# A change to a kernel

A Trainium2 kernel in raw Bass. Each change is traced through the code before it is run; then its result is given, and at the end why.

## The inputs

From the reference program:

~~~python
D_MODEL = 1024
BATCH = 1
SEQ = 512
DEPTH = 1
N_MEM = 256
D_MIX = D_MODEL
D_A = D_MIX // 4
D_B = D_MIX // 4
D_C = D_MIX // 2
H_A = 4
H_B = 4
H_C = 4
DH_A = D_A // H_A
DH_B = D_B // H_B
DH_C = D_C // H_C
CHUNK = 128
CONV_B = 31
CONV_C = 4
CONV_F = 3
N_XHEADS = 4
DH_X = D_MODEL // N_XHEADS
D_FF = ((8 * D_MODEL // 3 + 255) // 256) * 256
D_IN = 2 * D_A + 2 * D_B + 2 * D_C + 2 * H_C
RMS_EPS = 1e-6
LN_EPS = 1e-5
DEPTH_2 = 2
NSA_HEADS = 8
NSA_KV_GROUPS = 2
NSA_HPG = NSA_HEADS // NSA_KV_GROUPS
NSA_HEAD_DIM = 64
NSA_WIDTH = NSA_HEADS * NSA_HEAD_DIM
NSA_KV_WIDTH = NSA_KV_GROUPS * NSA_HEAD_DIM
NSA_N_KV = 6
CMP_BLOCK = 32
CMP_STRIDE = 16
SEL_BLOCK = 64
SEL_TOP_N = 16
WINDOW = 512
NSA_QBLOCK = 64
POOL_WINDOWS = (2, 4, 8, 16)
POOL_GROUPS = len(POOL_WINDOWS)
POOL_WIDTH = D_MODEL - NSA_WIDTH
POOL_GROUP_DIM = POOL_WIDTH // POOL_GROUPS
A_IN = NSA_WIDTH + NSA_N_KV * NSA_KV_WIDTH + 3 * NSA_HEADS + POOL_WIDTH
GLA_HEADS = 4
GLA_KEY_WIDTH = D_MODEL // 2
def setup_inputs(seed=0):
    out = dict(first_inputs(seed))
    for name, value in second_inputs(seed + 1).items():
        if name != "x":
            out[name + "_2"] = value
    return out
def setup_inputs(seed=0):
    import zlib
    import numpy as np
    out = dict(_drawn_inputs(seed))
    spreads = {}
    factors = {'b_igate': 64.0,
     'ln_a_g': 8.0,
     'ln_a_b': 8.0,
     'conv_b_b': 4.263,
     'gn_b_g': 8.0,
     'gn_b_b': 8.0,
     'conv_c_b': 3.972,
     'hn_c_g': 7.498,
     'skip_c': 8.0,
     'norm_x_g': 8.0,
     'norm_mem_g': 8.0,
     'norm_ffn_g': 4.052,
     'conv_f_b': 5.231,
     'a_cmp_pos_2': 7.066,
     'a_cmp_b1_2': 39.956,
     'c_gate_b_2': 5.258}
    for name, (base, spread) in spreads.items():
        noise = np.random.default_rng([zlib.crc32(name.encode()), seed]).standard_normal(out[name].shape)
        drawn = base * np.exp(spread * noise) if base else spread * noise
        out[name] = __import__('jax').numpy.asarray(drawn.astype(out[name].dtype))
    for name, factor in factors.items():
        out[name] = (out[name] * factor).astype(out[name].dtype)
    return out
~~~

## The kernel

This version passes the check below. Parts that the changes do not touch are left out, as marked.

~~~python
from contextlib import ExitStack
import numpy as np
import concourse.bass as bass
from concourse import mybir
F32 = mybir.dt.float32
F32R = mybir.dt.float32r
BF16 = mybir.dt.bfloat16
ACT = mybir.ActivationFunctionType
ALU = mybir.AluOpType
AX = mybir.AxisListType
P = 128
D = 1024
S = 512
MEM = 256
KC = D // P
TB = S // P
DFF = 2816
FC = DFF // P
HID = 4096
GROUPS = HID // P // KC
CONV_B, CONV_C, CONV_F = 31, 4, 3
RING = 4
TILE = KC * P
RMS_EPS, LN_EPS = 1e-6, 1e-5
ALPHA = 4.0 ** 0.25
N_CMP, CMP_BLOCK, CMP_STRIDE = 31, 32, 16
GLA_CHUNK = 64
NEG = -1e30
GLU_GROUPS = [8, 8, 6]
STAGES = [("mix_in", 17), ("mem_kv", 16), ("mix_out", 8), ("xq", 8), ("xo", 8),
          ("glu0", 24), ("glu1", 24), ("glu2", 20),
          ("nsa_in", 15), ("nsa_out", 8), ("mlp_a", 64), ("gla_in", 25), ("gla_out", 8), ("mlp_b", 64)]
START, END = {}, {}
_at = 0
for _name, _n in STAGES:
    START[_name], END[_name] = _at, _at + _n
    _at += _n
N_TILES = _at
NORMS = ["mix", "mem", "xat", "ffn", "fin", "ln1a", "ln2a", "ln1b", "ln2b"]
LAYER_NORMS = NORMS[5:]
KEPT = ["fin", "ln1a", "ln2a", "ln1b"]
BEFORE_STAGE = {"mix": "mix_in", "xat": "xq", "ffn": "glu0", "fin": "nsa_in", "ln1a": "mlp_a", "ln2a": "gla_in",
                "ln1b": "mlp_b", "ln2b": "mix_in"}
HALF = KC // 2
def chunks_before(name):
    return KC * NORMS.index(name)
PARAMS = [("norm_mix_g", 8), ("norm_x_g", 8), ("norm_mem_g", 8), ("norm_ffn_g", 8), ("final_g", 8),
          ("ln1_g", 16), ("ln1_b", 16), ("ln2_g", 16), ("ln2_b", 16),
          ("conv_b_w", 2 * CONV_B), ("conv_b_b", 2), ("gn_b_g", 2), ("gn_b_b", 2),
# ... lines 50 to 58 stand in the diff
def group_of(b):
    return 2 * BATCHES[b][0] + BATCHES[b][1]
def last_of(group):
    return max(b for b in range(len(BATCHES)) if group_of(b) == group)
def columns(table):
    at, out = 0, {}
    for name, n in table:
        out[name] = (at, n)
        at += n
    return out, at
def tile_of(w, k0, kc, cols):
    out = np.zeros((P, KC, P), np.float32)
    block = w[k0 * P:(k0 + kc) * P, cols]
    out[:, :kc, :block.shape[1]] = block.reshape(kc, P, block.shape[1]).transpose(1, 0, 2)
    return out.reshape(P, TILE)
def chunk(c):
    return slice(c * P, (c + 1) * P)
def weight_stream(i):
    w_in, w_up, w_down = i["w_in"][0], i["w_up"][0], i["w_down"][0]
    a_in, c_in = i["a_w_in_2"][0], i["c_w_in_2"][0]
    tiles = []
    def add(w, cols, k0=0, kc=KC):
        tiles.append(tile_of(w, k0, kc, cols))
    def add_wide(w, width):
        per = TILE // width
        for k0 in range(0, KC, per):
            tiles.append(w[k0 * P:(k0 + per) * P].reshape(per, P, width).transpose(1, 0, 2).reshape(P, TILE))
    gates = np.zeros((D, P), np.float32)
    gates[:, 0:4], gates[:, 32:36] = w_in[:, 2048:2052], w_in[:, 2052:2056]
    add(gates, slice(0, P))
    for c in [8, 9, 10, 11, 6, 7, 4, 5, 12, 13, 14, 15]:
        add(w_in, chunk(c))
    add_wide(w_in[:, 256:512], 256)
    for c in (0, 1):
# ... lines 93 to 111 left out
    add_wide(np.concatenate([a_in[:, 512 + c * P:512 + (c + 1) * P] for c in (3, 5)], axis=1), 256)
    order = np.arange(512).reshape(2, 4, 64).transpose(1, 0, 2).reshape(512)
    q = a_in[:, :512].reshape(D, 2, 4, 64).transpose(0, 2, 1, 3).reshape(D, 512)
# ... lines 115 to 137 left out
    return np.stack(tiles)
def by_feature(v):
    v = np.asarray(v)
    v = v.reshape(-1, v.shape[-1] // P, P)
    return v.transpose(2, 0, 1).reshape(P, -1)
def pack(table, values):
    where, width = columns(table)
    out = np.zeros((P, width), np.float32)
    for name, (at, n) in where.items():
        v = np.asarray(values[name])
        out[:v.shape[0], at:at + n] = v.reshape(v.shape[0], n)
    return out
def params(i):
    col4 = lambda v: v[0][:, None]
    return pack(PARAMS, {
        "norm_mix_g": by_feature(i["norm_mix_g"][0]), "norm_x_g": by_feature(i["norm_x_g"][0]),
        "norm_mem_g": by_feature(i["norm_mem_g"][0]), "norm_ffn_g": by_feature(i["norm_ffn_g"][0]),
        "final_g": by_feature(i["final_g"]),
        "ln1_g": by_feature(i["ln1_g_2"]), "ln1_b": by_feature(i["ln1_b_2"]),
        "ln2_g": by_feature(i["ln2_g_2"]), "ln2_b": by_feature(i["ln2_b_2"]),
        "conv_b_w": by_feature(i["conv_b_w"][0]), "conv_b_b": by_feature(i["conv_b_b"][0]),
        "gn_b_g": by_feature(i["gn_b_g"][0]), "gn_b_b": by_feature(i["gn_b_b"][0]),
        "conv_c_w": by_feature(i["conv_c_w"][0]), "conv_c_b": by_feature(i["conv_c_b"][0]),
        "hn_c_g": by_feature(i["hn_c_g"][0]), "skip_c": by_feature(i["skip_c"][0]),
        "conv_f_w": by_feature(i["conv_f_w"][0]), "conv_f_b": by_feature(i["conv_f_b"][0]),
        "pool_scale": by_feature(i["a_pool_scale_2"][0]),
        "cmp_b1": np.concatenate([i["a_cmp_b1_2"][0].T] * 2),
        "cmp_pos": np.concatenate([i["a_cmp_pos_2"][0].transpose(2, 0, 1).reshape(64, 64)] * 2),
        "gate_b": by_feature(i["c_gate_b_2"][0]), "gla_g": by_feature(i["c_norm_g_2"][0]),
        "b_igate": col4(i["b_igate"]), "b_fgate": col4(i["b_fgate"])})
def block_diagonal(w):
    out = np.zeros((P, w.shape[1], P), np.float32)
    out[:64, :, :64] = w
    out[64:, :, 64:] = w
    return out
def shape_constants():
    r = np.arange(P)
    avg64 = (r[:, None] // 64 == r[None, :] // 64) / 64.0
    row_sel = np.zeros((4, 4, P))
# ... lines 177 to 192 stand in the diff
    cmp01 = np.zeros((P, TB, 32)); cmp_neg = np.zeros((P, TB, 32))
    cmp01[..., :N_CMP] = seen
    cmp_neg[..., :N_CMP] = np.where(seen, 0.0, NEG)
    pool_inv = np.zeros((P, 4, 16))
    for g in range(4):
        pool_inv[:, g] = 1.0 / np.minimum(np.arange(1, 17), 2 ** (g + 1))
    j = np.arange(P) % GLA_CHUNK
    gla01 = j[:, None] <= np.arange(GLA_CHUNK)[None, :]
    return pack(SMALL2, {
        "gate_w2": i["c_gate_w2_2"][0], "pool_w": i["a_pool_w_2"][0].transpose(1, 0, 2).reshape(P, 512),
        "cmp_w2": block_diagonal(i["a_cmp_w2_2"][0].transpose(1, 0, 2)).reshape(P, 256),
        "cmp_neg": cmp_neg.reshape(P, TB * 32), "cmp01": cmp01.reshape(P, TB * 32),
        "keep": np.broadcast_to(np.arange(S) % GLA_CHUNK != 0, (P, S)),
        "gla01": gla01, "pool_inv": pool_inv.reshape(P, 64)})
def memory_map(nc):
    m = {}
    at = 16512
    def place(name, shape, dtype, offset):
        m[name] = nc.alloc_sbuf_tensor_at(name, [P] + shape, dtype, offset=offset, align_bytes=4)[:]
    def region(nbytes):
        nonlocal at
        start = at
        at += nbytes
        return start
    def fill(start, table):
        for name, shape in table:
            place(name, shape, F32, start)
            start += 4 * int(np.prod(shape))
        return start
    ring = region(4 * RING * TILE)
    place("raw", [RING, TILE], F32, ring)
    place("w_hi", [RING, KC, P], F32R, region(4 * RING * TILE))
    place("w_lo", [RING, KC, P], F32R, region(4 * RING * TILE))
    place("h", [KC, S], F32, region(4 * KC * S))
# ... lines 227 to 233 left out
    place("const", [columns(CONSTS)[1]], F32, region(4 * columns(CONSTS)[1]))
    place("par", [columns(PARAMS)[1]], F32, region(4 * columns(PARAMS)[1] + 8))
    place("alpha_b", [32], F32, region(4 * 32))
    place("ident_h", [P], BF16, region(2 * P))
    place("causal_h", [P], BF16, region(2 * P))
    small = region(4 * max(columns(SMALL1)[1], columns(SMALL2)[1]))
    place("small1", [columns(SMALL1)[1]], F32, small)
# ... lines 241 to 246 left out
    e = fill(a, [("xc", [4, S + CONV_C - 1]), ("xconv", [4, S]), ("b_in", [2, S + CONV_B - 1]), ("v_tok", [TB, 256]),
                 ("v_stats", [TB, 6]), ("v_mv", [TB, 2]), ("v_rstd", [TB]), ("g_col", [TB, 4]), ("em_col", [TB, 4]),
                 ("cell_r", [TB]), ("cell_s", [TB])])
    assert e <= end, (e, end)
    fill(x, [("q_c", [S]), ("k_c", [S]), ("v_c", [TB, P + 1]), ("w_c", [TB, S]), ("p_c", [TB, S]), ("cell_tok", [TB, P])])
# ... lines 252 to 254 left out
    place("row_M", [S], F32, arena - 4 * S)
# ... lines 256 to 283 left out
class Program:
    def __init__(self, nc, ctx, dram):
        self.nc, self.ctx, self.dram = nc, ctx, dram
        self.m = memory_map(nc)
        self.acc = ctx.enter_context(nc.psum_tensor("acc", [P, RING, 512], F32))[:]
        self.misc = ctx.enter_context(nc.psum_tensor("misc", [P, 4, 512], F32))[:]
        self.sems = {}
        self.tables = [(self.m["const"], columns(CONSTS)[0]), (self.m["par"], columns(PARAMS)[0]),
                       (self.m["small1"], columns(SMALL1)[0]), (self.m["small2"], columns(SMALL2)[0])]
# ... lines 293 to 297 left out
    def sem(self, name):
        if name not in self.sems:
            self.sems[name] = self.ctx.enter_context(self.nc.semaphore(name))
        return self.sems[name]
    def view(self, name):
        for tensor, where in self.tables:
            if name in where:
                at, n = where[name]
                return tensor[:, at:at + n]
        raise KeyError(name)
    def col(self, name, c, rows=P):
        return self.view(name)[0:rows, c:c + 1]
class Own:
    def __init__(self, engine, sem, base=0):
        self.engine, self.sem, self.base, self.n = engine, sem, base, 0
    def mark(self, instruction):
        instruction.then_inc(self.sem, 1)
        self.n += 1
        return self.n
    def settle(self, n=None):
        self.engine.wait_ge(self.sem, self.base + (self.n if n is None else n))
    def link(self, instruction):
        self.mark(instruction)
        self.settle()
def blk(b, n=P):
    return slice(b * n, (b + 1) * n)
def bf(ap):
    return ap.bitcast(F32)
def tensor_program(pr, pe):
    nc, m, acc, misc, sem = pr.nc, pr.m, pr.acc, pr.misc, pr.sem
    mm, turn = nc.tensor.matmul, nc.tensor.transpose
    ident, ones = pr.view("ident"), pr.view("ones")
# ... lines 330 to 349 left out
    def opening_of(t0, first_tile, hi, lo, high, ready, before, kc=KC, also=None, ready_before=None):
# ... lines 351 to 377 left out
                for i in range(per):
                    k = j * per + i
                    mm(out, hi[:, k, blk(b)], w_hi[:, blk(i, width)], start=k == 0 and first, stop=False)
                    mm(out, hi[:, k, blk(b)], w_lo[:, blk(i, width)], start=False, stop=False)
                    last = mm(out, lo[:, k, blk(b)], w_hi[:, blk(i, width)], start=False,
                              stop=k == KC - 1 and final)
            last.then_inc(sem("tile_done"), 1)
    def stage(name, hi, lo, n, at=0, norm=None):
        if norm:
            opening(START[name], START[name], norm)
        for i in range(3 if norm else 0, n):
            t = START[name] + at + i
            dense(t, t % RING, hi, lo)
    def sum_squares(name, n=S):
        pe.wait_ge(sem("norm_added"), chunks_before(name) + KC)
        mm(pr.norm_banks(name, n)[1], ones, m["sum_sq"][:, 0:n], start=True, stop=True).then_inc(sem("norm_summed"), 1)
    def sum_features(name, part):
        i = LAYER_NORMS.index(name)
        pe.wait_ge(sem("ln_sum"), 2 * i + part + 1)
        mm(misc[:, 0, :], ones, m["sum_h"], start=True, stop=True).then_inc(sem("ln_mean"), 1)
    pe.wait_ge(sem("const_in"), 16)
    sum_squares("mix")
    opening(0, 0, "mix")
    pe.wait_ge(sem("norm_rstd"), 1)
    sum_squares("mem", MEM)
    stage("mix_in", x_hi, x_lo, 10, at=3)
    pe.wait_ge(sem("xconv"), 4)
    pe.wait_ge(sem("rows"), 2)
    for sb in range(TB):
        turn(misc[:, 0, blk(sb, 4)], m["z"][0:4, 0, blk(sb)], ident[0:4, 0:4])
    pe.wait_ge(sem("rows"), 4)
    for sb in range(TB):
        last = turn(misc[:, 0, 16 + 4 * sb:20 + 4 * sb], m["row_em"][0:4, blk(sb)], ident[0:4, 0:4])
    last.then_inc(sem("row_cols"), 1)
# ... lines 412 to 418 stand in the diff
        t = START["mem_kv"] + c
        pe.wait_ge(sem("weights_split"), t + 1)
        pe.wait_ge(sem("tile_out"), t)
        for k in range(KC):
            mm(acc[:, 0, 0:MEM], m["w_hi"][:, t % RING, k], m["mn_hi"][:, k], start=k == 0, stop=False)
            mm(acc[:, 0, 0:MEM], m["w_hi"][:, t % RING, k], m["mn_lo"][:, k], start=False, stop=False)
            last = mm(acc[:, 0, 0:MEM], m["w_lo"][:, t % RING, k], m["mn_hi"][:, k], start=False, stop=k == KC - 1)
        last.then_inc(sem("tile_done"), 1)
    def mem_v(half, j):
        t = START["mem_kv"] + 8 + 4 * half + j
        pe.wait_ge(sem("weights_split"), t + 1)
        if j == 0:
            pe.wait_ge(sem("tile_out"), t)
        w_hi, w_lo = (m[w][:, t % RING].rearrange("p k n -> p (k n)") for w in ("w_hi", "w_lo"))
        for b in range(MEM // P):
            if b and j == 0:
                pe.wait_ge(sem("cell_y"), 3)
            for i in range(2):
                k = 2 * j + i
                mm(acc[:, b], m["mn_hi"][:, k, blk(b)], w_hi[:, blk(i, 512)], start=k == 0, stop=False)
                mm(acc[:, b], m["mn_hi"][:, k, blk(b)], w_lo[:, blk(i, 512)], start=False, stop=False)
                last = mm(acc[:, b], m["mn_lo"][:, k, blk(b)], w_hi[:, blk(i, 512)], start=False, stop=k == KC - 1)
        last.then_inc(sem("tile_done"), 1)
    def conv_mean(c):
        pe.wait_ge(sem("conv_b"), c + 1)
        mm(misc[:, 2 + c], pr.view("avg64"), m["conv_b"][:, c], start=True, stop=True).then_inc(sem("std_mean"), 1)
    def conv_var(c):
        pe.wait_ge(sem("std_sq"), c + 1)
        mm(misc[:, c], pr.view("avg64"), m["sq"][:, c], start=True, stop=True).then_inc(sem("std_var"), 1)
    def gating(c):
# ... lines 449 to 460 stand in the diff
            pe.wait_ge(sem("p_c"), 4 * head)
        mm(acc[:, 3], row_sel[0:4, head], m["row_M"][0:4], start=True, stop=True).then_inc(sem("M_spread"), 1)
        xconv = m["xconv"][:, head]
        mm(misc[:, 0, :], wqkv[:, 0, head], xconv, start=True, stop=True).then_inc(sem("qkv"), 1)
        mm(misc[:, 1, :], wqkv[:, 1, head], xconv, start=True, stop=True).then_inc(sem("qkv"), 1)
        for tb in range(TB):
            at = CONV_C - 1 + tb * P
# ... lines 468 to 478 stand in the diff
        scores(0, misc[:, 0, :], start=True, stop=True).then_inc(sem("scores_c"), 1)
        scores(1, misc[:, 1, 0:3 * P], start=True, stop=False)
        scores(3, misc[:, 1, 3 * P:], start=False, stop=True).then_inc(sem("scores_c"), 1)
        pe.wait_ge(sem("qkv_out"), 3 * head + 3)
        scores(2, acc[:, 2, 0:2 * P], start=True, stop=True).then_inc(sem("scores_c"), 1)
    def cell_out(head):
        if head:
            pe.wait_ge(sem("cell_norm"), head)
        else:
            pe.wait_ge(sem("y_a"), 2)
        pe.wait_ge(sem("p_c"), 4 * head + 4)
        for tb in range(TB):
            for sb in range(tb + 1):
                last = mm(misc[:, 2 + tb // 2, blk(tb % 2, P + 1)], m["p_c"][:, sb, blk(tb)], m["v_c"][:, sb],
                          start=tb % 2 == 0 and sb == 0, stop=tb % 2 == 1 and sb == tb)
        last.then_inc(sem("cell"), 1)
    def cell_turn(head):
        pe.wait_ge(sem("cell_norm"), head + 1)
        if head:
            pe.wait_ge(sem("cell_y"), head)
        for tb in range(TB):
            last = turn(acc[:, 1 if head < 3 else 3, blk(tb)], m["cell_tok"][:, tb], ident)
        last.then_inc(sem("cell_turned"), 1)
    pe.wait_ge(sem("tile_out"), START["mem_kv"])
    pe.wait_ge(sem("row_cols_out"), 2)
    cell_in(0)
    pe.wait_ge(sem("norm_ready"), chunks_before("mem") + KC)
    mem_k(0)
    for c in range(2):
        conv_mean(c)
    for c in range(2):
        gating(c)
    cell_scores(0)
    mem_k(1)
    cell_out(0)
    for head in range(1, 4):
# ... lines 515 to 537 left out
        for tb in range(TB):
# ... lines 539 to 548 left out
    for head in range(4):
# ... lines 550 to 553 left out
        for tb in range(TB):
            pe.wait_ge(sem("xa_p"), 4 * head + tb + 1)
            for mb in range(2):
                last = turn(misc[:, 2 + mb, blk(tb)], m["p_x"][:, head % 2, tb, blk(mb)], ident)
# ... lines 558 to 584 left out
    def nsa_tile(j, after=None):
# ... lines 586 to 599 left out
    for tb in range(TB):
        last = turn(misc[:, 2, tb * 32:tb * 32 + 24], m["gate_f"][0:24, blk(tb)], ident[0:24, 0:24])
# ... lines 602 to 604 left out
    cmp_w2 = pr.view("cmp_w2").rearrange("p (i e) -> p i e", i=2)
# ... lines 606 to 615 left out
        tb = k - 4
# ... lines 617 to 626 left out
    for half in range(2):
        pe.wait_ge(sem("cmp_p"), half + 1)
        for j in range(4):
            last = turn(misc[:, 1 + half, blk(j)], m["e_c"][:, half, j // 2, blk(j % 2, 4)].rearrange("p c n -> p (c n)"),
                        ident)
        last.then_inc(sem("cmp_turned"), 1)
    pe.wait_ge(sem("tile_out"), END["nsa_in"])
    def n_scores(b):
        tb, br, c0, heads = BATCHES[b]
# ... lines 636 to 642 left out
        for g in range(2):
            for i in range(heads):
                last = mm(acc[:, b % 2 * 2 + g, i * n + tb * P:(i + 1) * n], m["ident_h"], m["causal_h"],
# ... lines 646 to 649 left out
    for tb in range(TB):
        if tb == 0:
            pe.wait_ge(sem("cmp_pt"), 2)
        bank = (0, 3, 1, 2)[tb]
# ... lines 654 to 657 left out
    def n_turn(b):
        tb, br, c0, heads = BATCHES[b]
        for g in range(2):
# ... lines 661 to 663 left out
            for j in range(heads * (tb + 1)):
                last = turn(misc[:, g, blk(j)], m["p_n"][:, b % 2, g, blk(j)], ident)
            last.then_inc(sem("n_turned"), 1)
    def n_values(b):
        tb, br, c0, heads = BATCHES[b]
        done = c0 + heads == 4
        for g in range(2):
# ... lines 671 to 673 left out
            for i in range(heads):
                for sb in range(tb + 1):
                    last = mm(misc[:, 2 + g, (c0 + i) * 65:(c0 + i + 1) * 65], m["pt_n"][:, b % 2, g, blk(i * (tb + 1) + sb)],
                              m["v_br"][:, sb, 2 * br + g], start=c0 == 0 and i == 0 and sb == 0,
                              stop=done and i == heads - 1 and sb == tb)
            last.then_inc(sem("n_values"), 1)
    def n_feature(tb, turned):
        pe.wait_ge(sem("n_norm"), 4 * tb + 4)
        pe.wait_ge(sem("n_pt0"), turned)
        for j in range(4):
            last = turn(misc[:, 0, blk(j)], m["o_tok"][:, tb, blk(j)], ident)
# ... lines 685 to 687 left out
        tb, br, c0, heads = BATCHES[b]
# ... lines 689 to 696 left out
    pool_w = pr.view("pool_w").rearrange("p (g n) -> p g n", g=4)
# ... lines 698 to 733 left out
    gate_w2 = pr.view("gate_w2").rearrange("p (h n) -> p h n", h=4)
    pe.wait_ge(sem("tile_out"), START["gla_in"] + 1)
    for head in range(4):
# ... lines 737 to 753 left out
    def gla_scores(head):
# ... lines 755 to 762 left out
        for tb in range(TB):
            last = turn(misc[:, 3, blk(tb)], m["k_g"][:, head, blk(tb)], ident)
# ... lines 765 to 779 left out
        bank = misc[:, 2 + tb // 2] if head == 3 else acc[:, 2 + tb // 2]
# ... lines 781 to 788 left out
        for tb in range(TB):
# ... lines 790 to 797 left out
    def gla_feature(head, e):
# ... lines 799 to 804 left out
        bank = misc[:, c // 7]
        for tb in range(TB):
            last = turn(bank[:, blk(tb)], m["y_tok"][:, tb, blk(e)], ident)
# ... lines 808 to 842 left out
def scalar_program(pr, act):
    nc, m, acc, misc, sem = pr.nc, pr.m, pr.acc, pr.misc, pr.sem
    f = nc.scalar.activation
    z = m["z"]
    own = Own(act, sem("act_step"))
# ... lines 848 to 850 left out
    def out_wide(t, last, dst, func=ACT.Copy, src=None):
        act.wait_ge(sem("tile_done"), last + 1)
        f(dst, acc[:, t % RING] if src is None else src, func).then_inc(sem("tile_out"), 1)
    def rsqrt(dst, src, scale, eps, name):
        own.link(f(dst, src, ACT.Ln, bias=eps, scale=scale))
        f(dst, dst, ACT.Exp, scale=-0.5).then_inc(sem(name), 1)
# ... lines 857 to 862 left out
        before = chunks_before(name)
# ... lines 864 to 890 left out
    def residual_ln(name, t0):
# ... lines 892 to 905 left out
        bias, at = name[:3] + "_b", KC * (name[3] == "b")
        alpha_b = m["alpha_b"][:, 16 * (name[2] == "2"):]
        def high(k):
            f(m["x_hi"][:, k], banks[k % 3], ACT.Identity, bias=pr.col(bias, at + k)).then_inc(sem("norm_high"), 1)
        def keep(k):
            f(m["h"][:, k], banks[k % 3], ACT.Identity, scale=ALPHA, bias=alpha_b[:, at + k:at + k + 1])\
                .then_inc(sem("norm_kept"), 1)
        def final(k):
            f(m["h"][:, k], banks[k % 3], ACT.Identity, bias=pr.col(bias, at + k)).then_inc(sem("out_ready"), 1)
# ... lines 915 to 930 left out
    act.wait_ge(sem("tile_done"), 1)
    own.mark(f(z[0:4, 0], acc[0:4, 0], ACT.Identity, bias=pr.col("b_igate", 0, 4)))
    fr, rt = z[0:4, 1], m["row_t"][0:4]
    out(0, 0, fr, ACT.Identity, src=acc[32:36, 0], bias=pr.col("b_fgate", 0, 4))
    for c in range(2):
        out(1 + c, (1 + c) % RING, m["xc"][:, c, CONV_C - 1:])
    act.wait_ge(sem("tile_out"), 1)
    own.link(f(rt, fr, ACT.Abs))
    own.link(f(rt, rt, ACT.Exp, scale=-1.0))
    f(rt, rt, ACT.Ln, bias=1.0).then_inc(sem("row_ln"), 1)
    out(3, 3, m["xc"][:, 2, CONV_C - 1:])
    out(4, 0, m["xc"][:, 3, CONV_C - 1:])
    rms_high("mem", m["mn_hi"], MEM)
    for c in range(2):
        out(5 + c, (5 + c) % RING, z[:, 2 + c], ACT.Sigmoid)
    for c in range(4):
        act.wait_ge(sem("xconv_pre"), c + 1)
        f(m["xconv"][:, c], misc[:, c, :], ACT.Silu).then_inc(sem("xconv"), 1)
    act.wait_ge(sem("tile_out"), 9)
    for c in range(4):
        out(9 + c, (9 + c) % RING, m["oc_gate"][:, c], ACT.Sigmoid)
    logs()
    act.wait_ge(sem("row_cols"), 1)
    f(m["g_col"], misc[:, 0, 0:16].rearrange("p (b h) -> p b h", b=TB), ACT.Copy, scale=-1.0)\
        .then_inc(sem("row_cols_out"), 1)
    f(m["em_col"], misc[:, 0, 16:32].rearrange("p (b h) -> p b h", b=TB), ACT.Exp, scale=-1.0)\
        .then_inc(sem("row_cols_out"), 1)
    for i in range(2):
        out_wide(13 + i, 14, m["v_tok"][:, 2 * i:2 * i + 2], ACT.Gelu,
                 src=acc[:, (13 + i) % RING].rearrange("p (b n) -> p b n", b=2))
    for c in range(2):
        out(15 + c, (15 + c) % RING, m["u_a"][:, c], ACT.Gelu)
    logs()
    act.wait_ge(sem("row_cols_out"), 2)
# ... lines 965 to 977 stand in the diff
            f(dst, misc[:, x, :], ACT.Copy, scale=(float(P) ** -0.5, 1.0)[x]).then_inc(sem("qkv_out"), 1)
        act.wait_ge(sem("qkv"), 3 * head + 3)
        f(m["v_c"][:, :, 0:P], acc[:, 2].rearrange("p (b n) -> p b n", b=TB), ACT.Copy).then_inc(sem("qkv_out"), 1)
    def mem_k(c):
        out(START["mem_kv"] + c, 0, m["mem_k"][:, c], src=acc[:, 0, 0:MEM])
    def mem_v(half):
        out_wide(0, START["mem_kv"] + 8 + 4 * half + 3, m["mem_v"][:, 0, blk(half, 512)])
        f(m["mem_v"][:, 1, blk(half, 512)], acc[:, 1], ACT.Copy).then_inc(sem("tile_out"), 3)
    def cell_root(head):
        act.wait_ge(sem("cell_var"), head + 1)
        rsqrt(m["cell_s"], m["cell_s"], 1.0, LN_EPS, "cell_root")
    def cell_gain(head):
        act.wait_ge(sem("cell_turned"), head + 1)
        bank = acc[:, 1 if head < 3 else 3]
        f(bank, bank, ACT.Copy, scale=pr.col("hn_c_g", head)).then_inc(sem("cell_gained"), 1)
    weights_off(0)
    qkv_out(0)
    act.wait_ge(sem("v_a_stats"), 1)
    rsqrt(m["v_rstd"], m["v_mv"][:, :, 1], 1.0, LN_EPS, "v_a_rstd")
    mem_k(0)
    for c in range(2):
        act.wait_ge(sem("std_centred"), c + 1)
        f(m["sq"][:, c], m["conv_b"][:, c], ACT.Square).then_inc(sem("std_sq"), 1)
    weights_diagonal(0)
    mem_k(1)
    for head in range(1, 4):
        weights_off(head)
        qkv_out(head)
        cell_root(head - 1)
        mem_k(2 * head)
        weights_diagonal(head)
        mem_k(2 * head + 1)
        cell_gain(head - 1)
    cell_root(3)
# ... lines 1012 to 1016 left out
    for c in range(2):
        act.wait_ge(sem("std_scaled"), c + 1)
        f(m["conv_b"][:, c], m["conv_b"][:, c], ACT.Silu, scale=pr.col("gn_b_g", c), bias=pr.col("gn_b_b", c))\
# ... lines 1020 to 1032 left out
    def x_exp(head):
        for tb in range(TB):
# ... lines 1035 to 1037 left out
            f(m["p_x"][:, head % 2, tb], misc[:, tb % 2, 0:MEM], ACT.Exp, scale=1.0 / 16, bias=m["xa_neg"][:, tb:tb + 1],
              accum_out=m["xa_sum"][:, tb:tb + 1]).then_inc(sem("xa_exp"), 1)
    x_exp(0)
    for head in range(4):
# ... lines 1042 to 1079 left out
    f(m["hid_k"][:, 0:N_CMP], misc[:, 0, 0:N_CMP], ACT.Gelu_apprx_tanh, bias=pr.col("cmp_b1", 0))\
        .then_inc(sem("cmp_act"), 1)
    f(m["hid_v"][:, :, 0:N_CMP], misc[:, 0, 32:32 + N_CMP].unsqueeze(1).to_broadcast([P, 4, N_CMP]), ACT.Gelu_apprx_tanh,
      bias=pr.col("cmp_b1", 1)).then_inc(sem("cmp_act"), 1)
# ... lines 1084 to 1087 left out
    for c in range(1, 4):
        out(t0 + 11 + c, (t0 + 11 + c) % RING, m["u_n"][:, c, 16:])
        if c >= 2:
            act.wait_ge(sem("cmp_gap"), c - 1)
            e = m["e_c"][:, c - 2, :, :, 0:N_CMP]
            f(e, e, ACT.Exp).then_inc(sem("cmp_exp"), 1)
    act.wait_ge(sem("cmp_turned"), 1)
    f(m["pct"][:, 0:4], misc[:, 1, :].rearrange("p (j n) -> p j n", j=4), ACT.Copy).then_inc(sem("cmp_pt"), 1)
    def n_exp(b):
        tb, br, c0, heads = BATCHES[b]
        n = (tb + 1) * P
        for g in range(2):
# ... lines 1100 to 1102 left out
            for i in range(heads):
                last = f(m["p_n"][:, b % 2, g, i * n:(i + 1) * n], acc[:, b % 2 * 2 + g, i * n:(i + 1) * n], ACT.Exp,
                         bias=m["n_neg"][:, b % 2, g, i:i + 1])
# ... lines 1106 to 1113 left out
        tb, br, c0, heads = BATCHES[b]
# ... lines 1115 to 1150 left out
    for head in range(4):
# ... lines 1152 to 1154 left out
        own.link(f(gz, misc[:, head, :], ACT.Identity, bias=pr.col("gate_b", head)))
        own.link(f(gt, gz, ACT.Abs))
        own.link(f(gt, gt, ACT.Exp, scale=-1.0))
        f(gt, gt, ACT.Ln, bias=1.0).then_inc(sem("gla_ln"), 1)
        act.wait_ge(sem("gla_b"), head + 1)
        f(gz, gb, ACT.Exp, scale=1.0 / 16).then_inc(sem("gla_exp"), 1)
        f(gt, gb, ACT.Exp, scale=-1.0 / 16).then_inc(sem("gla_exp"), 1)
        own.mark(f(m["decay"][:, head], gb.rearrange("p (n c) -> p n c", c=GLA_CHUNK)[:, :, GLA_CHUNK - 1],
                   ACT.Exp, scale=1.0 / 16))
        act.wait_ge(sem("gla_rest"), head + 1)
        f(gz, gz, ACT.Exp, scale=1.0 / 16).then_inc(sem("gla_exp"), 1)
# ... lines 1166 to 1175 left out
        bank = misc[:, 2 + tb // 2] if head == 3 else acc[:, 2 + tb // 2]
        return bank[:, blk(tb % 2, 256)]
    def gla_rstd(head):
        if head:
            act.wait_ge(sem("gla_scaled"), head)
        for tb in range(TB):
            act.wait_ge(sem("gla_o"), 4 * head + 2 * (tb // 2) + 2)
            own.mark(f((gz, gt)[tb // 2][:, blk(tb % 2, 256)], o_bank(head, tb), ACT.Square, accum_out=m["ss_g"][:, tb:tb + 1]))
# ... lines 1184 to 1212 left out
def vector_program(pr, dve):
    nc, m, acc, misc, sem = pr.nc, pr.m, pr.acc, pr.misc, pr.sem
    v = nc.vector
    z, h, xt = m["z"], m["h"], m["xt"]
    own = Own(dve, sem("dve_step"))
# ... lines 1218 to 1223 left out
        before = chunks_before(name)
# ... lines 1225 to 1233 left out
        before = chunks_before(name)
# ... lines 1235 to 1266 left out
    def residual_ln(name, t0, add):
# ... lines 1268 to 1282 left out
        for k in range(HALF, KC):
            own.mark(v.scalar_tensor_tensor(h[:, k], sums, -1.0 / (HALF * P), h[:, k], ALU.mult, ALU.add))
        own.mark(v.scalar_tensor_tensor(part, sums, -1.0 / P, total, ALU.mult, ALU.add))
# ... lines 1286 to 1301 left out
        def centre(k):
            return own.mark(v.scalar_tensor_tensor(h[:, k], sums, -1.0 / D, h[:, k], ALU.mult, ALU.add))
# ... lines 1304 to 1321 left out
        def add(k, first=None):
# ... lines 1323 to 1328 left out
    for j, bias in enumerate(("ln1_b", "ln2_b")):
        own.mark(v.tensor_scalar(m["alpha_b"][:, blk(j, 16)], pr.view(bias), ALPHA, None, ALU.mult))
# ... lines 1331 to 1334 left out
    own.mark(v.memset(m["xc"][:, :, 0:CONV_C - 1], 0.0))
    own.mark(v.memset(m["b_in"][:, :, 0:CONV_B - 1], 0.0))
    dve.wait_ge(sem("const_in"), 16)
    own.mark(v.tensor_copy(m["ident_h"], pr.view("ident")))
    own.mark(v.tensor_copy(m["causal_h"], pr.view("causal_neg")))
    dve.wait_ge(sem("small1_in"), 16)
    ws = pr.view("wsT").rearrange("p (h t) -> p h t", h=4)
    own.settle()
    def conv_step(dst, src, w, bias, add):
        if bias is not None:
            return v.tensor_scalar(dst, src, w, bias, ALU.mult, ALU.add)
        return v.scalar_tensor_tensor(dst, src, w, add, ALU.mult, ALU.add)
    dve.wait_ge(sem("tile_out"), 5)
    dve.wait_ge(sem("norm_high"), 2 * KC)
    before = own.n
    for j in range(CONV_C):
        for c in range(4):
            if j:
                own.settle(before + 4 * (j - 1) + c + 1)
            step = conv_step(misc[:, c, :], m["xc"][:, c, j:j + S], pr.col("conv_c_w", 4 * j + c),
                             pr.col("conv_c_b", c) if j == 0 else None, misc[:, c, :])
            if j < CONV_C - 1:
                own.mark(step)
            else:
                step.then_inc(sem("xconv_pre"), 1)
    li, fr, row = z[0:4, 0], z[0:4, 1], lambda name: m[name][0:4]
    dve.wait_ge(sem("row_ln"), 1)
    own.link(v.scalar_tensor_tensor(fr, fr, 0.0, row("row_t"), ALU.min, ALU.subtract))
    v.tensor_tensor_scan(row("row_F"), fr, fr, 0.0, ALU.add, ALU.min).then_inc(sem("rows"), 1)
    for c in range(2):
        dve.wait_ge(sem("tile_out"), 7 + c)
        dve.wait_ge(sem("tile_done"), 8 + c)
        v.tensor_tensor(m["b_in"][:, c, CONV_B - 1:], acc[:, (7 + c) % RING], z[:, 2 + c], ALU.mult)\
            .then_inc(sem("tile_out"), 1)
    dve.wait_ge(sem("rows"), 1)
    v.tensor_tensor(li, row("row_F"), li, ALU.subtract).then_inc(sem("rows"), 1)
    dve.wait_ge(sem("rows"), 2)
    v.tensor_tensor_scan(row("row_M"), li, li, 0.0, ALU.min, ALU.min).then_inc(sem("rows"), 1)
# ... lines 1373 to 1379 stand in the diff
    for j in range(CONV_B):
        for c in range(2):
            if j:
                own.settle(before + 2 * (j - 1) + c + 1)
            elif c == 0:
                own.settle()
            step = conv_step(misc[:, 2 + c, :] if j < CONV_B - 1 else m["conv_b"][:, c], m["b_in"][:, c, j:j + S],
                             pr.col("conv_b_w", 2 * j + c), pr.col("conv_b_b", c) if j == 0 else None, misc[:, 2 + c, :])
            if j < CONV_B - 1:
                own.mark(step)
            else:
                step.then_inc(sem("conv_b"), 1)
    dve.wait_ge(sem("tile_out"), 15)
    for tb in range(TB):
        own.mark(v.bn_stats(m["v_stats"][:, tb], m["v_tok"][:, tb]))
    own.settle()
    for tb in range(TB):
        last = v.bn_aggr(m["v_mv"][:, tb], m["v_stats"][:, tb])
        if tb < TB - 1:
            own.mark(last)
    last.then_inc(sem("v_a_stats"), 1)
    for c in range(2):
        dve.wait_ge(sem("std_mean"), c + 1)
        v.tensor_tensor(m["conv_b"][:, c], m["conv_b"][:, c], misc[:, 2 + c, :], ALU.subtract)\
            .then_inc(sem("std_centred"), 1)
    dve.wait_ge(sem("v_a_rstd"), 1)
    vt, mv = m["v_tok"], m["v_mv"]
    for tb in range(TB):
        own.mark(v.tensor_scalar(vt[:, tb], vt[:, tb], mv[:, tb, 0:1], m["v_rstd"][:, tb:tb + 1],
                                 ALU.subtract, ALU.mult))
    before = own.n - TB
    for tb in range(TB):
        own.settle(before + tb + 1)
        own.mark(v.tensor_tensor(vt[:, tb], vt[:, tb], pr.view("ln_a_g"), ALU.mult))
    for tb in range(TB):
        own.settle(before + TB + tb + 1)
        last = v.tensor_tensor(vt[:, tb], vt[:, tb], pr.view("ln_a_b"), ALU.add)
        if tb < TB - 1:
            own.mark(last)
    last.then_inc(sem("v_a_ready"), 1)
    dve.wait_ge(sem("tile_out"), START["mem_kv"])
    for c in range(2):
        dve.wait_ge(sem("gating"), c + 1)
# ... lines 1423 to 1433 stand in the diff
    def sums(tb):
        return misc[:, 2 + tb // 2, blk(tb % 2, P + 1)]
    def cell_norm(head):
        r, s = m["cell_r"], m["cell_s"]
        den = misc[:, 2:4, 0:2 * (P + 1)].rearrange("p q (j n) -> p q j n", j=2)[:, :, :, P]
        dve.wait_ge(sem("cell"), head + 1)
        size = r.rearrange("p (q j) -> p q j", q=2)
        own.mark(v.tensor_scalar(size, den, -1.0, None, ALU.mult))
        for tb in range(TB):
            own.mark(v.bn_stats(m["v_stats"][:, tb], sums(tb)[:, 0:P]))
        own.settle()
        own.link(v.tensor_tensor(size, den, size, ALU.max))
        own.link(v.tensor_tensor(r, r, m["em_col"][:, :, head], ALU.max))
        own.mark(v.reciprocal(r, r))
        for tb in range(TB):
            own.mark(v.bn_aggr(m["v_mv"][:, tb], m["v_stats"][:, tb]))
# ... lines 1450 to 1455 stand in the diff
            dve.wait_ge(sem("cell_turned"), head)
        for tb in range(TB):
            last = v.tensor_scalar(m["cell_tok"][:, tb], sums(tb)[:, 0:P], mv[:, tb, 0:1], s[:, tb:tb + 1],
                                   ALU.subtract, ALU.mult)
            if tb < TB - 1:
                own.mark(last)
        last.then_inc(sem("cell_norm"), 1)
    def cell_final(head):
        bank = acc[:, 1 if head < 3 else 3]
# ... lines 1465 to 1470 stand in the diff
        cell_weights(head)
        cell_final(head - 1)
        cell_norm(head)
    for c in range(2):
        dve.wait_ge(sem("std_rstd"), c + 1)
        v.tensor_tensor(m["conv_b"][:, c], m["conv_b"][:, c], misc[:, c, :], ALU.mult).then_inc(sem("std_scaled"), 1)
    cell_final(3)
    for c in range(KC):
        dve.wait_ge(sem("y_high"), c + 1)
        v.tensor_tensor(m["y_lo"][:, c], m["y_mix"][:, c], bf(m["y_hi"][:, c]), ALU.subtract).then_inc(sem("y_ready"), 1)
    residual_rms("xat", stage_add("mix_out"))
    rms("xat", h, "norm_x_g", m["x_hi"], m["x_lo"])
    def x_max(head, tb):
        dve.wait_ge(sem("xa_scores"), 4 * head + tb + 1)
        own.link(v.tensor_reduce(m["xa_max"][:, tb:tb + 1], misc[:, tb % 2, 0:MEM], AX.X, ALU.max))
        v.tensor_scalar(m["xa_neg"][:, tb:tb + 1], m["xa_max"][:, tb:tb + 1], -1.0 / 16, None, ALU.mult)\
            .then_inc(sem("xa_max"), 1)
    def x_norm(head, tb):
        dve.wait_ge(sem("xa_exp"), 4 * head + tb + 1)
        own.link(v.reciprocal(m["xa_sum"][:, tb:tb + 1], m["xa_sum"][:, tb:tb + 1]))
        p = m["p_x"][:, head % 2, tb]
        v.tensor_scalar(p, p, m["xa_sum"][:, tb:tb + 1], None, ALU.mult).then_inc(sem("xa_p"), 1)
    def x_out(head):
        for c in (2 * head, 2 * head + 1):
            dve.wait_ge(sem("xa_o"), c + 1)
            split(acc[:, c % 4, :], m["y_hi"][:, c], m["y_lo"][:, c], "xa_y")
    x_max(0, 0)
    for i in range(16):
        if i < 15:
            x_max((i + 1) // 4, (i + 1) % 4)
        x_norm(i // 4, i % 4)
        if i % 4 == 3 and i > 3:
            x_out(i // 4 - 1)
    x_out(3)
# ... lines 1505 to 1509 left out
    conv_w = pr.view("conv_f_w").rearrange("p (j f) -> p j f", j=CONV_F)
    conv_bias = pr.view("conv_f_b")
    def glu_group(g, t0, n, step, norm=None):
        def scalar(view, j):
            if isinstance(g, int):
                return view[:, 8 * g + j:8 * g + j + 1]
            return view[:, j:j + 9][:, bass.ds(g * 8, 1)]
# ... lines 1517 to 1545 left out
    pos = pr.view("cmp_pos").rearrange("p (i j) -> p i j", i=2)
    own.mark(v.memset(m["u_n"][:, :, 0:16], 0.0))
    for i in range(2):
        dve.wait_ge(sem("tile_out"), t0 + 2 + i)
        halves = m["k_cmp"][:, i].rearrange("p (b j) -> p b j", j=CMP_STRIDE)
        for half in range(2):
            j = blk(half, CMP_STRIDE)
            v.tensor_tensor(m["blocks"][:, i, :, j], halves[:, half:half + N_CMP],
                            pos[:, i, j].unsqueeze(1).to_broadcast([P, N_CMP, CMP_STRIDE]), ALU.add)\
                .then_inc(sem("blocks"), 1)
    dve.wait_ge(sem("blocks"), 4)
    own.mark(v.memset(m["v_br"][:, :, :, 64:65], 1.0))
    own.mark(v.memset(m["kc"], 0.0))
    own.mark(v.memset(m["hid_k"], 0.0))
    own.mark(v.memset(m["hid_v"], 0.0))
    own.mark(v.memset(m["e_c"], 0.0))
# ... lines 1562 to 1569 left out
    for c in range(4):
        own.mark(v.tensor_copy(m["vc"][blk(c, 32), :, c],
# ... lines 1572 to 1576 left out
    neg = pr.view("cmp_neg").rearrange("p (h b n) -> p h b n", h=2, b=2)[:, :, :, 0:N_CMP]
    seen = pr.view("cmp01").rearrange("p (h b n) -> p h b n", h=2, b=2)[:, :, :, 0:N_CMP]
    mx, sm = m["c_mx"], m["c_sum"]
    def spread(a):
        return a.unsqueeze(2).to_broadcast([P, 16, N_CMP])
    def every(a):
        return a.unsqueeze(2).to_broadcast([P, 2, 8, N_CMP])
# ... lines 1584 to 1591 left out
    for half in range(2):
# ... lines 1593 to 1599 left out
        for b in range(2):
            own.mark(v.tensor_tensor(sm[:, blk(b, 8)].rearrange("p (g c) -> p g c", g=2),
# ... lines 1602 to 1608 left out
        tb, br, c0, heads = BATCHES[b]
# ... lines 1610 to 1617 left out
    def n_norm(group):
        tb, br = group // 2, group % 2
        if group:
            dve.wait_ge(sem("n_norm"), 2 * group)
        for g in range(2):
# ... lines 1623 to 1627 left out
            for c in range(4):
                head = m["o_tok"][:, tb, blk(4 * g + c, 64)]
                last = v.scalar_tensor_tensor(head, o[:, c, 0:64], r[:, c:c + 1], head, ALU.mult, ALU.add)
                if c < 3:
                    own.mark(last)
# ... lines 1633 to 1637 left out
    inv = pr.view("pool_inv").rearrange("p (g t) -> p g t", g=4)
# ... lines 1639 to 1658 left out
    for tb in range(TB):
# ... lines 1660 to 1664 left out
        tb, br, c0, heads = BATCHES[b]
# ... lines 1666 to 1704 left out
    own.mark(v.memset(m["att_g"], 0.0))
    per_chunk = gb.rearrange("p (n c) -> p n c", c=GLA_CHUNK)
    for head in range(4):
        dve.wait_ge(sem("gla_ln"), head + 1)
        own.link(v.scalar_tensor_tensor(gz, gz, 0.0, gt, ALU.min, ALU.subtract))
        v.tensor_tensor_scan(gb, pr.view("keep"), gz, 0.0, ALU.mult, ALU.add).then_inc(sem("gla_b"), 1)
        dve.wait_ge(sem("gla_exp"), 3 * head + 2)
        own.mark(v.tensor_tensor(m["kt_g"][:, head], m["k_g"][:, head], gt, ALU.mult))
        own.mark(v.scalar_tensor_tensor(m["q_g"][:, head], m["q_g"][:, head], float(P) ** -0.5, gz, ALU.mult, ALU.mult))
        own.settle()
        v.tensor_tensor(gz.rearrange("p (n c) -> p n c", c=GLA_CHUNK),
                        per_chunk[:, :, GLA_CHUNK - 1:].to_broadcast([P, 8, GLA_CHUNK]), per_chunk, ALU.subtract)\
# ... lines 1717 to 1719 left out
    def gla_local(head):
# ... lines 1721 to 1723 left out
        for odd in range(2):
            rows = blk(odd, 64)
            v.tensor_tensor(m["att_g"][rows, head % 2, :, blk(odd, 64)], misc[rows, 0, 0:256].rearrange("p (b n) -> p b n", b=TB),
                            pr.view("gla01")[rows].unsqueeze(1).to_broadcast([64, TB, GLA_CHUNK]), ALU.mult)\
# ... lines 1728 to 1741 left out
        bank = misc[:, 2 + tb // 2] if head == 3 else acc[:, 2 + tb // 2]
        return bank[:, blk(tb % 2, 256)]
    def gla_scale(head):
# ... lines 1745 to 1747 left out
        for tb in range(TB):
            last = v.tensor_scalar(m["y_tok"][:, tb], o_bank(head, tb), m["rstd_g"][:, tb:tb + 1], None, ALU.mult)
            if tb < TB - 1:
                own.mark(last)
# ... lines 1752 to 1786 left out
    nc, m, sem = pr.nc, pr.m, pr.sem
# ... lines 1788 to 1805 left out
    m, sem, dram = pr.m, pr.sem, pr.dram
# ... lines 1807 to 1831 left out
        pr = Program(nc, ctx, dram)
# ... lines 1833 to 1848 left out
def kernel(**inputs):
    import concourse.bacc as bacc
    from concourse.bass_utils import run_bass_kernel_spmd as run
    i = {name: np.asarray(a) for name, a in inputs.items()}
    by_chunk = lambda a: np.ascontiguousarray(a.T.reshape(KC, P, -1).transpose(1, 0, 2))
    w1 = i["a_cmp_w1_2"][0].reshape(2 * CMP_BLOCK, 64, 64).transpose(1, 0, 2)
    arrays = {"x": by_chunk(i["x"][0]), "mem": by_chunk(i["mem"][0]), "weights": weight_stream(i),
              "const": shape_constants(), "par": params(i), "small1": small1(i), "small2": small2(i),
              "w_cmp": block_diagonal(w1).reshape(P, 2, CMP_BLOCK, P)}
# ... lines 1858 to 1863 left out
    return out.transpose(1, 0, 2).reshape(1, D, S).transpose(0, 2, 1)
~~~

## The check

Each version is built for the chip and then run in the instruction-level simulator with its race detector on. The run must end, and the outputs must be finite and agree with the reference within bounds. A version can fail by a data race, a semaphore race, a deadlock, NaN or inf, wrong values, a read of memory that it has not written, or a refusal by the build. The simulator fills memory that was never written with NaN and refuses most reads of bytes that still belong to an earlier tile.

## Change 1, to the kernel above

~~~diff
--- before.py
+++ after.py
@@ -50,9 +50,9 @@
           ("conv_c_w", 4 * CONV_C), ("conv_c_b", 4), ("hn_c_g", 4), ("skip_c", 4),
           ("conv_f_w", FC * CONV_F), ("conv_f_b", FC), ("pool_scale", 4), ("cmp_b1", 2), ("cmp_pos", 64),
           ("gate_b", 4), ("gla_g", 2), ("b_igate", 1), ("b_fgate", 1)]
-CONSTS = [("ident", P), ("tri01", P), ("causal_neg", P), ("avg64", P), ("ones", P),
-          ("row_sel", 4 * P)]
-SMALL1 = [("wqkv", 12 * P), ("wsT", 4 * P), ("ln_a_g", 256), ("ln_a_b", 256), ("b_s", 4 * P)]
+CONSTS = [("ident", P), ("causal_T", P), ("causal_neg", P), ("avg64", P), ("ones", P),
+          ("row_sel", 4 * P), ("half_sel", P)]
+SMALL1 = [("wqkv", 12 * P), ("wsT", 4 * P), ("ln_a_g", 256), ("ln_a_b", 256), ("b_s", 2 * P)]
 SMALL2 = [("gate_w2", 512), ("pool_w", 512), ("cmp_w2", 256), ("cmp_neg", 4 * 32), ("cmp01", 4 * 32),
           ("keep", 512), ("gla01", GLA_CHUNK), ("pool_inv", 64)]
 BATCHES = [(tb, br, c0, n) for tb, n in enumerate((4, 2, 1, 1)) for br in range(2) for c0 in range(0, 4, n)]
@@ -177,16 +177,17 @@
     for h in range(4):
         row_sel[h, h, :] = 1.0
     return pack(CONSTS, {
-        "ident": np.eye(P), "tri01": r[:, None] <= r[None, :],
+        "ident": np.eye(P), "causal_T": np.where(r[:, None] <= r[None, :], 0.0, NEG),
         "causal_neg": np.where(r[None, :] <= r[:, None], 0.0, NEG),
-        "avg64": avg64, "ones": np.ones((P, P)), "row_sel": row_sel.reshape(4, 4 * P)})
+        "avg64": avg64, "ones": np.ones((P, P)), "row_sel": row_sel.reshape(4, 4 * P),
+        "half_sel": r[None, :] // 64 == np.arange(2)[:, None]})
 def small1(i):
     wqkv = np.stack([i["w_q_c"][0], i["w_k_c"][0], i["w_v_c"][0]])
     return pack(SMALL1, {
         "wqkv": wqkv.transpose(2, 0, 1, 3).reshape(P, 12 * P),
         "wsT": i["w_s"][0].transpose(2, 0, 1).reshape(P, 4 * P),
         "ln_a_g": np.broadcast_to(i["ln_a_g"][0], (P, 256)), "ln_a_b": np.broadcast_to(i["ln_a_b"][0], (P, 256)),
-        "b_s": i["b_s"][0].reshape(1, 4 * P)})
+        "b_s": i["b_s"][0].reshape(2, 2, P).transpose(1, 0, 2).reshape(2, 2 * P)})
 def small2(i):
     t = np.arange(S).reshape(TB, P).T
     seen = (np.arange(N_CMP) * CMP_STRIDE + CMP_BLOCK - 1)[None, None, :] <= t[:, :, None]
@@ -412,7 +413,7 @@
     tokens(13, 256, x_hi, x_lo, TB)
     stage("mix_in", x_hi, x_lo, 2, at=15)
     ws = pr.view("wsT").rearrange("p (h t) -> p h t", h=4)
-    b_s = pr.view("b_s")
+    b_s, half_sel = pr.view("b_s"), pr.view("half_sel")
     row_sel = pr.view("row_sel").rearrange("p (h n) -> p h n", h=4)
     wqkv = pr.view("wqkv").rearrange("p (x h e) -> p x h e", x=3, h=4)
     def mem_k(c):
@@ -449,12 +450,12 @@
         pe.wait_ge(sem("small1_in"), 16)
         pe.wait_ge(sem("v_a_ready"), 1)
         pe.wait_ge(sem("std_centred"), c + 1)
+        mm(misc[:, 2 + c], half_sel[0:2], b_s[0:2, blk(c)].unsqueeze(1).to_broadcast([2, TB, P]), start=True, stop=False)
         for tb in range(TB):
             for hh in range(2):
                 head = 2 * c + hh
-                out = misc[blk(hh, 64), 2 + c, blk(tb)]
-                mm(out, m["v_tok"][:, tb, blk(head, 64)], ws[:, head], start=True, stop=False)
-                last = mm(out, ones[0:1, 0:64], b_s[0:1, blk(head)], start=False, stop=True)
+                last = mm(misc[blk(hh, 64), 2 + c, blk(tb)], m["v_tok"][:, tb, blk(head, 64)], ws[:, head],
+                          start=False, stop=tb == TB - 1)
         last.then_inc(sem("gating"), 1)
     def cell_in(head):
         if head:
@@ -468,11 +469,6 @@
             last = mm(acc[:, 2, blk(tb)], m["xc"][:, head, at:at + P], wqkv[:, 2, head], start=True, stop=True)
         last.then_inc(sem("qkv"), 1)
     def cell_scores(head):
-        pe.wait_ge(sem("w_off"), head + 1)
-        mm(acc[:, 3], row_sel[0:4, head], m["row_M"][0:4], start=True, stop=False)
-        for sb in range(TB):
-            last = mm(acc[:, 3, blk(sb)], m["causal_h"], m["ident_h"], start=False, stop=sb == TB - 1)
-        last.then_inc(sem("M_masked"), 1)
         pe.wait_ge(sem("qkv_out"), 3 * head + 2)
         def scores(sb, out, **more):
             return mm(out, m["k_c"][:, blk(sb)], m["q_c"][:, sb * P:S], **more)
@@ -965,13 +961,12 @@
     def weights_off(head):
         act.wait_ge(sem("M_spread"), head + 1)
         for sb in range(TB - 1):
-            last = f(m["w_c"][:, sb, (sb + 1) * P:], acc[:, 3, (sb + 1) * P:], ACT.Exp, bias=m["g_col"][:, sb, head:head + 1])
-        last.then_inc(sem("w_off"), 1)
+            f(m["w_c"][:, sb, (sb + 1) * P:], acc[:, 3, (sb + 1) * P:], ACT.Exp, bias=m["g_col"][:, sb, head:head + 1])\
+                .then_inc(sem("w_off"), 1)
     def weights_diagonal(head):
-        act.wait_ge(sem("M_masked"), head + 1)
         for sb in range(TB):
-            f(m["w_c"][:, sb, blk(sb)], acc[:, 3, blk(sb)], ACT.Exp, bias=m["g_col"][:, sb, head:head + 1])\
-                .then_inc(sem("w_exp"), 1)
+            act.wait_ge(sem("w_masked"), 4 * head + sb + 1)
+            f(m["w_c"][:, sb, blk(sb)], m["w_c"][:, sb, blk(sb)], ACT.Exp).then_inc(sem("w_exp"), 1)
     def qkv_out(head):
         for x, dst in enumerate((m["q_c"], m["k_c"])):
             act.wait_ge(sem("qkv"), 3 * head + x + 1)
@@ -1373,7 +1368,7 @@
     dve.wait_ge(sem("rows"), 3)
     v.tensor_tensor(row("row_em"), row("row_F"), row("row_M"), ALU.subtract).then_inc(sem("rows"), 1)
     for head in range(4):
-        own.mark(v.tensor_tensor(ws[:, head], ws[:, head], pr.view("tri01"), ALU.mult))
+        own.mark(v.scalar_tensor_tensor(ws[:, head], pr.view("causal_T"), -1.0, ws[:, head], ALU.is_ge, ALU.mult))
     dve.wait_ge(sem("tile_out"), 9)
     dve.wait_ge(sem("xconv"), 4)
     before = own.n
@@ -1423,11 +1418,20 @@
         v.tensor_tensor(m["u_a"][:, c], m["u_a"][:, c], misc[:, 2 + c, :], ALU.mult).then_inc(sem("y_a"), 1)
     dve.wait_ge(sem("norm_ready"), KC)
     own.link(v.memset(m["v_c"][:, :, P:], 1.0))
+    def cell_diagonal(head):
+        dve.wait_ge(sem("M_spread"), head + 1)
+        dve.wait_ge(sem("row_cols_out"), 1)
+        for sb in range(TB):
+            if head:
+                dve.wait_ge(sem("p_c"), 4 * head)
+            v.scalar_tensor_tensor(m["w_c"][:, sb, blk(sb)], acc[:, 3, blk(sb)], m["g_col"][:, sb, head:head + 1],
+                                   pr.view("causal_T"), ALU.add, ALU.add).then_inc(sem("w_masked"), 1)
     def cell_weights(head):
         for sb, bank, at, counted in ((0, misc[:, 0], 0, 1), (1, misc[:, 1], 0, 2), (3, misc[:, 1], 3 * P, 2),
                                       (2, acc[:, 2], 0, 3)):
             n = S - sb * P
             dve.wait_ge(sem("w_exp"), 4 * head + sb + 1)
+            dve.wait_ge(sem("w_off"), 3 * head + min(sb + 1, TB - 1))
             dve.wait_ge(sem("scores_c"), 3 * head + counted)
             v.tensor_tensor(m["p_c"][:, sb, sb * P:], bank[:, at:at + n], m["w_c"][:, sb, sb * P:], ALU.mult)\
                 .then_inc(sem("p_c"), 1)
@@ -1450,6 +1454,8 @@
         own.settle()
         own.link(v.tensor_tensor(s, r, mv[:, :, 1], ALU.mult))
         v.tensor_tensor(s, s, r, ALU.mult).then_inc(sem("cell_var"), 1)
+        if head < 3:
+            cell_diagonal(head + 1)
         dve.wait_ge(sem("cell_root"), head + 1)
         own.link(v.tensor_tensor(s, s, r, ALU.mult))
         if head:
@@ -1465,6 +1471,7 @@
         dve.wait_ge(sem("cell_gained"), head + 1)
         own.link(v.scalar_tensor_tensor(bank, m["xconv"][:, head], pr.col("skip_c", head), bank, ALU.mult, ALU.add))
         v.tensor_tensor(m["y_mix"][:, 4 + head], bank, m["oc_gate"][:, head], ALU.mult).then_inc(sem("cell_y"), 1)
+    cell_diagonal(0)
     cell_weights(0)
     cell_norm(0)
     for head in range(1, 4):
~~~

### Trace

1. Hunks in order.
 - Tables: `tri01` becomes `causal_T`, `half_sel` is added to CONSTS, and `b_s` shrinks from 4*P to 2*P columns.
 - Values: `causal_T` holds 0 or NEG, `half_sel` is 2x128, and `b_s` is re-laid as two rows.
 - PE `gating`: one opening matmul for the bias into `misc[:, 2 + c]`, then accumulating matmuls.
 - PE `cell_scores`: the `w_off` wait, the M/mask rewrite of `acc[:, 3]` and `M_masked` are removed.
 - ACT: `w_off` now counts 3 per head. `weights_diagonal` waits `w_masked` and runs Exp in place on `w_c`.
 - DVE: `ws` is masked through `is_ge`. New `cell_diagonal` reads `acc[:, 3]`, `g_col`, `causal_T` and writes `w_c` diagonals. `cell_weights` gains a `w_off` wait. Calls are added in `cell_norm` and before `cell_weights(0)`.

2. Space. CONSTS grows by 128 columns, 512 B. SMALL1 goes from 1536+512+256+256+512 = 3072 to 2816 columns. SMALL2 is 2176, so the maximum falls by 256 columns, 1024 B. The total shrinks by 512 B.

3. Does the new `ws` mask equal the old one? `(causal_T >= -1.0) * ws` gives 1 where the value is 0 and 0 where it is -1e30, with the condition `r[:, None] <= r[None, :]`, identical to `tri01`. `const_in` and `small1_in` are waited on earlier in this program. Other users of the name `tri01` could only be in left-out lines; the printed ones have none.

4. Bias layout. `reshape(2, 2, P).transpose(1, 0, 2)` puts head 2c+hh at row hh, columns blk(c). `half_sel[k, m] = (m // 64 == k)`, so the opening matmul gives `out[m, tb*128+n] = b_s[2c + m//64, n]`. For c=1, m=70 this is head 3, which is what the old `ones` matmul with `blk(head)` added at partitions 64..127. The right operand is [2, 4, 128] with a zero step, 512 columns, one bank; rows 0:2 are written by `pack`. The output is written flat as [128, 512]; the element counts agree.

5. Do the accumulation flags hold? The opening matmul has `start=True` over 128 partitions and 512 columns, so it clears the bank's bits in all four quadrants and sets them all. The eight following matmuls have `start=False` and add. The Trainium skill's page on PSUM says a matmul without the first flag adds where the bit is set. `stop` falls at tb=3 for hh=0 (partitions 0..63) and hh=1 (64..127), so each quadrant receives a last flag. In the old form each start was on its own 64x128 block with its pair following at once. The bank is free: `std_centred >= c+1` still precedes the opening. Sums agree.

6. Is the diagonal mask the same? The old `causal_h.T @ ident_h` gave `causal_neg[n, m]`, 0 where m <= n. `causal_T[p, n]` is 0 where p <= n. The new value is (M + g) + mask, then Exp with no bias; the old was exp(M + mask + g). With -1e30 the result is exp of a huge negative, 0. Operands: one PSUM tensor, one SBUF tensor, one fp32 pointer scalar; all start at partition 0. That respects the one-PSUM-input limit of VectorE.

7. Who writes `g_col` first? ACT, with the first `row_cols_out` increment; the second comes from `em_col` on the same FIFO engine. `row_cols_out >= 1` therefore means `g_col` is done.

8. Counts. `w_off`: head 0 reaches 1, 2, 3; head 3 reaches 10, 11, 12. `cell_weights` waits `3*head + min(sb+1, 3)`: head 0: 1 for sb=0, 2 for sb=1, 3 for sb=3 and sb=2; head 3, sb=3: 12. Row sb's off-diagonal Exp is exactly increment sb+1, and sb=3 has none. `w_masked`: 4*head+sb+1 on ACT against four increments per head from DVE alone; last 16 = 16. `w_exp` keeps its numbering.

9. Could `w_c` be overwritten early? `cell_diagonal(h)` waits `p_c >= 4*h`, so all products of head h-1, which had waited on `w_exp`, are finished. `weights_off(h)` starts after `M_spread`, and PE's `cell_in(h)` waits `p_c >= 4*h` first. The off-diagonal and diagonal columns are disjoint. For head 0, `w_c` lies in the reused x region: DVE waits `tile_out >= START["mem_kv"]`, `norm_ready` and `M_spread`, at least the orders that guarded ACT's first write there.

10. Could `acc[:, 3]` be rewritten while still being read? The removed PE wait on `w_off` guarded the in-bank rewrite, which is gone as well. The next write is `cell_in(h+1)`, behind `p_c >= 4*(h+1)`. Each `p_c` follows `w_exp` (hence `w_masked`, hence the DVE read), and all three `w_off` counts. `cell_turn(3)` waits `cell_norm >= 4`, later still. The removed `w_off` wait guarded nothing in `misc` 0, 1 or `acc` 2, which `qkv_out` covers.

11. Deadlock? DVE in `cell_norm(0)` now waits `M_spread >= 2` before `cell_root`. ACT already runs `weights_off(1)`, which waits `M_spread >= 2`, before `cell_root(0)`, so the old code needed that matmul at the same point. `cell_in(1)` needs only `p_c >= 4`, issued by DVE earlier. ACT's `weights_diagonal(1)` needs `w_masked` 5..8, which DVE issues before waiting on `cell_root`. For head 0, `cell_diagonal(0)` follows `gating` 2, needing `std_centred` and `v_a_ready`, both produced before ACT reaches `weights_diagonal(0)`. The chain is acyclic. PE lines 515 to 537 are left out.

12. DVE and ACT reading bank 3 together? For head 0, DVE has waited on `v_a_rstd`, which ACT raises after `weights_off(0)`; ordered. For heads 1 to 3, `cell_diagonal(h)` and `weights_off(h)` both wait on `M_spread >= h+1` and neither waits on the other, so both may read `acc[:, 3]` at once. The Trainium skill's PSUM page says such a pair collides on the chip, reads against reads included. Whether the check counts two reads is not settled by the code; no bytes are written, so as a data race there is no conflict of values. In `residual_ln`, ACT's `high(k)` and `keep(k)` both read `banks[k % 3]`, but the DVE side of that bank is left out and gives no answer. This stays an open risk.

13. Weighing: values, counts, memory lifetimes and wait chains all close. The one unclosed point is the unordered two-reader access to `acc[:, 3]` in heads 1 to 3, possible rather than certain, and harmful only if the check treats read against read as a bank conflict. The riskiest new write-side access, DVE's `w_c` diagonal, is closed by `dve.wait_ge(sem("p_c"), 4 * head)`. The forecast is a pass, with a bank conflict as the leading alternative.

Verdict before the run: it passes the check (chance of passing: 70 in 100).

### Result

The version failed with a data race.

~~~text
PsumBankConflict: PSUM bank conflict (core 0): DVE READ(acc) and the earlier Activation READ(acc) both use PSUM bank 3, partitions 0-31, and nothing orders them: the earlier instruction is Activation instruction #81 and engine DVE is only synchronized with Activation instructions through #77.
Prior Instruction I-460 : ACT Activation out=[dt.float32@w_c_88_set+1408:[[2048, 128], [1, 128]]] in=[dt.float32@acc_set+1920:[[2048, 128], [1, 128]], dt.float32@g_col_81_set+9:[[16, 128], [1, 1]], 1, 0] func=ActivationFunctionType.Exp  update:S[w_off]++1
Current Instruction I-2264 : DVE TensorScalarPtr wait:S[p_c]>=4 out=[dt.float32@w_c_88_set:[[2048, 128], [1, 128]]] in=[dt.float32@acc_set+1536:[[2048, 128], [1, 128]], dt.float32@g_col_81_set+1:[[16, 128], [1, 1]], dt.float32@const_58_set+128:[[1280, 128], [1, 128]]] op0=AluOpType.add reverse0=False op1=AluOpType.add reverse1=False apply_transpose=False is_tensor_scalar_addr=False is_scalar_tensor_tensor=True is_tensor_tensor_scan=False negate_second_output=False  update:S[w_masked]++1
~~~

## Trying a fix

Step 12 found this fault. Offset `acc_set+1920` with `g_col_81_set+9` is ACT's last `weights_off(1)` read, sb=2, instruction #81; DVE's `acc_set+1536` with `g_col_81_set+1` is `cell_diagonal(1)`, sb=0, synchronized only through #77. DVE must wait for all three `w_off` increments.

~~~diff
--- before.py
+++ after.py
@@ -1420,4 +1420,5 @@
     own.link(v.memset(m["v_c"][:, :, P:], 1.0))
     def cell_diagonal(head):
+        dve.wait_ge(sem("w_off"), 3 * head + 3)
         dve.wait_ge(sem("M_spread"), head + 1)
         dve.wait_ge(sem("row_cols_out"), 1)
~~~

The wait places all three ACT reads of bank 3 before DVE's first. Counts are 3, 6, 9 and 12, three increments per head. The new risk is deadlock, but ACT issues `weights_off(head + 1)` before `cell_root(head)`, and its own predecessors need only results DVE has already given. ACT's diagonal Exp no longer reads PSUM. A hidden second fault in later heads or in the left-out PE lines is the remaining doubt, and a small one. Chance of passing: 91 in 100.

The patched version passed the check.

The pass confirms that waiting for all three `w_off` increments of a head closes the reported pair, and that heads 0 to 3 run without deadlock or another reported fault; the patched version was not run on a chip. The patch cures the fault. It gives up only the overlap of the two engines' reads of bank 3 in heads 1 to 3. The waits on `M_spread` in `cell_diagonal` and on `w_off` in `cell_weights` are now already met.

## Why change 1 failed

The deciding rule is in the Trainium skill's PSUM page: no two engines may use one bank and quadrant unordered, reads included. Before the change, ACT did both the off-diagonal and the diagonal reads of `acc[:, 3]` in its own queue, with PE's rewrite between them behind `w_off`, and DVE did not read the bank at that point.

A chip would be harmed whenever the reads overlap. That page measured ScalarE read against VectorE read raising `PSUM_COLLISION`, with mostly wrong data. Whether they overlap here was not run.

The trace in hindsight. Step 12 had bank, engines and missing order, which was enough to forecast a failure before the run. It then discounted the pair with "no bytes are written, so as a data race there is no conflict of values". That does not make the pair harmless: by the page the step itself cites, colliding reads mostly return wrong data.

Step 13 repeats the error by calling the access "harmful only if the check treats read against read as a bank conflict".

In step 11, `v_a_ready` is a DVE increment that nothing places before ACT reaches `weights_diagonal(0)`; the chain stays acyclic all the same, and the patched version ran to its end.

To carry over. When a change moves a PSUM read to another engine, check that the new read is ordered against every other engine's reads of that bank and quadrant as well as its writes. Two engines released by the same semaphore count are not ordered with each other by that count; another wait must order them.
